# A change to a kernel

A Trainium2 kernel in Tile. Each change is traced through the code before it is run; then its result is given, and at the end why.

## The inputs

From the reference program:

~~~python
D_MODEL = 1024
BATCH = 1
SEQ = 128
DEPTH = 2
DEC_BATCH = 1
DEC_SEQ = 512
PAST_LEN = 128
GRID_W = 64
D_MIX = D_MODEL
M_HEADS = 4
M_DK = 32
M_DV = 64
G_HEADS = 4
G_DK = 32
G_DV = 64
G_RANK = 16
G_TAU = 16.0
A_HEADS = 8
A_DNOPE = 64
A_DROPE = 32
A_DV = 64
A_DQ = 256
A_DC = 128
A_SCALE = (A_DNOPE + A_DROPE) ** -0.5
CHUNK = 64
Q_BLOCK = 128
ROPE_BASE = 10000.0
FFN_HIDDEN = ((8 * D_MODEL + 3 * 256 - 1) // (3 * 256)) * 256
ALPHA = (2 * DEPTH) ** 0.25
BETA = (8 * DEPTH) ** -0.25
IN_SPLITS = (M_HEADS * M_DK, M_HEADS * M_DK, M_HEADS * M_DV, M_HEADS * M_DV, 4 * M_HEADS,
             G_HEADS * G_DK, G_HEADS * G_DK, G_HEADS * G_DV, G_HEADS * G_DV, 2 * G_RANK,
             A_DQ, A_DC, A_DROPE)
IN_COLS = sum(IN_SPLITS)
kernel_name = 'hybrid_mlstm_gla_mla_diffusion_step'
~~~

The reference program's inputs, by name, type and shape:

~~~text
x_prompt: float32 [1, 128, 1024]
x_sample: float32 [1, 512, 1024]
state_mlstm_C: float32 [1, 2, 2, 4, 32, 64]
state_mlstm_n: float32 [1, 2, 2, 4, 32]
state_mlstm_m: float32 [1, 2, 2, 4]
state_gla_S: float32 [1, 2, 2, 4, 32, 64]
cache_mla_ckv: float32 [1, 2, 128, 128]
cache_mla_krope: float32 [1, 2, 128, 32]
c: float32 [1, 1024]
c_ctx: float32 [1024]
w_ada: float32 [2, 1024, 6144]
b_ada: float32 [2, 6144]
w_in: float32 [2, 1024, 2000]
m_gate_b: float32 [2, 16]
m_norm_g: float32 [2, 256]
g_w2: float32 [2, 2, 16, 128]
g_b2: float32 [2, 2, 128]
g_norm_g: float32 [2, 256]
a_q_norm_g: float32 [2, 256]
a_kv_norm_g: float32 [2, 128]
a_w_uq: float32 [2, 256, 768]
a_w_ukv: float32 [2, 128, 1024]
w_out: float32 [2, 1024, 1024]
ln1_g: float32 [2, 1024]
ln1_b: float32 [2, 1024]
w_ffn_gate: float32 [2, 1024, 2816]
w_ffn_up: float32 [2, 1024, 2816]
w_ffn_down: float32 [2, 2816, 1024]
ln2_g: float32 [2, 1024]
ln2_b: float32 [2, 1024]
~~~

## The kernel

This version passes the check below. Parts that the changes do not touch are left out, as marked.

~~~python
import numpy as np
import concourse.bass as bass
import concourse.tile as tile
from concourse import mybir
F32 = mybir.dt.float32
F32R = mybir.dt.float32r
U8 = mybir.dt.uint8
AF = mybir.ActivationFunctionType
ALU = mybir.AluOpType
AX = mybir.AxisListType
PSUM = bass.MemoryType.PSUM
DRAM = bass.MemoryType.DRAM
L = 2
D = 1024
NT = 5
FF = 2816
NM = FF // 128
# ... lines 18 to 24 stand in the diff
GO = (0, 256)
EXP_LN_SET = 6
def tcol(t):
    return (0, t * 128) if t < 2 else (1, (t - 2) * 128)
def build(nc, tc, I, O, dbg=None, layers=L, stop=None):
    V, S, P, T = nc.vector, nc.scalar, nc.gpsimd, nc.tensor
    def dma(out, in_):
        return nc.sync.dma_start(out=out, in_=in_)
    def pool(name, bufs=1, **kw):
        return tc.tile_pool(name=name, bufs=bufs, reuse_waits="tile", **kw)
    def act(out, in_, f, **kw):
        return S.activation(out=out, in_=in_, func=f, **kw)
    def tt(out, a, b, op, e=V):
        return e.tensor_tensor(out=out, in0=a, in1=b, op=op)
    def ts(out, a, s1, s2, o0, o1=None, e=V):
        if o1 is None:
            return e.tensor_scalar(out, a, s1, None, op0=o0)
        return e.tensor_scalar(out, a, s1, s2, op0=o0, op1=o1)
    def stt(out, a, s, b, o0, o1, e=V):
        return e.scalar_tensor_tensor(out=out, in0=a, scalar=s, in1=b, op0=o0, op1=o1)
    def mm(out, lhsT, rhs, start=True, stop=True):
        return T.matmul(out, lhsT, rhs, start=start, stop=stop)
    def mm3(out, a, b, start, stop):
        mm(out, a[0], b[0], start, False)
        mm(out, a[0], b[1], False, False)
        mm(out, a[1], b[0], False, stop)
    def show(name, ap):
        if dbg is not None:
            dbg(name, ap)
    def load_set(k):
        return S.add_instruction(mybir.InstLoadActFuncSet(name=nc.get_next_instruction_name(), act_func_set_id=k))
    ADD, SUB, MUL, MAX, MIN = ALU.add, ALU.subtract, ALU.mult, ALU.max, ALU.min
    from contextlib import ExitStack
    top = ExitStack()
# ... lines 59 to 73 stand in the diff
        r = raw()
        dma(r[:, :n] if len(src.shape) == 2 else
            r[:, :n].rearrange("p (a b) -> p a b", a=src.shape[1]), src)
        h = wp.tile([128, 1024], F32R, tag="wh", bufs=SPL, name="wh")
        l = wp.tile([128, 1024], F32R, tag="wl", bufs=SPL, name="wl")
        act(h[:, :n], r[:, :n], AF.Copy)
        tt(l[:, :n], r[:, :n], h[:, :n].bitcast(F32), SUB)
# ... lines 81 to 87 stand in the diff
    lvm = cst.tile([128, 5, 32], U8, name="lvm")
    lvf = raw("lvf")[:, :160].rearrange("p (a b) -> p a b", a=5)
    dma(lvf, I["c_lvm"])
    V.tensor_copy(lvm, lvf)
    dg2 = cst.tile([128, 32], F32, name="dg2")
    dma(dg2, I["c_dg2"])
# ... lines 94 to 107 left out
    act(scT[:, :, 0:2], cT, AF.Silu)
    tc.keep_in_program_order(load_set(EXP_LN_SET))
    grow = dram.tile([L, 2, 2, 1024], F32, name="grow")
    xsp = dram.tile([NT, 128, 1024], F32, name="xsp")
    modT = {}
    def ada(l, grp):
# ... lines 114 to 120 stand in the diff
                r = raw()
                dma(r, I["w_ada"][l, k * 128:(k + 1) * 128, grp * 2048 + hf * 1024: grp * 2048 + (hf + 1) * 1024])
                rs.append(r)
# ... lines 124 to 138 stand in the diff
        parts = {0: ((0, 0), (1, 2)), 1: ((2, 2),), 2: ((3, 0),)}[grp]
        for part, j0 in parts:
            V.tensor_copy(mt[:, part].rearrange("p (j b) c -> p b j c", j=2), trv[:, :, j0:j0 + 2, 0:2])
        if grp:
# ... lines 143 to 148 stand in the diff
        A = cst.tile([128, 8, 2], F32, tag="affA", bufs=2, name="affA")
        B = cst.tile([128, 8, 2], F32, tag="affB", bufs=2, name="affB")
        sh, sc = mt[:, 2 * which], mt[:, 2 * which + 1]
        ts(A, sc, 1.0, None, ADD)
        if ln is None:
            V.tensor_copy(B, sh)
        else:
            g = cst.tile([128, 2, 8], F32, tag="lnfm", bufs=2, name="lnfm")
            dma(g, I["ln_fm"][ln[0], :, 2 * ln[1]:2 * ln[1] + 2, :])
            gg = g[:, 0].unsqueeze(2).to_broadcast([128, 8, 2])
# ... lines 159 to 163 left out
    def hT_tiles():
        return [(hp.tile([128, 8, GN[g]], F32R, tag=f"h{g}", name=f"h{g}"),
                 hp.tile([128, 8, GN[g]], F32R, tag=f"l{g}", name=f"l{g}")) for g in range(2)]
    def to_hT(z, t, AB, hT, tmp_pool):
        g, o = tcol(t)
        c = 0 if t == 0 else 1
        A, B = AB
        for hf in range(2):
            tr = pb("hTt")
            for j in range(4):
                k = hf * 4 + j
                T.transpose(tr[:, j * 128:(j + 1) * 128], z[:, k * 128:(k + 1) * 128], ident)
# ... lines 176 to 182 stand in the diff
    def rstd_small(out, a, tp, eps, n):
        pr = a.shape[0]
        ae = tp.tile([128, n], F32, tag=f"rs_a{n}", bufs=2, name="rs_a")[:pr]
        y = tp.tile([128, n], F32, tag=f"rs_y{n}", bufs=2, name="rs_y")[:pr]
        t1 = tp.tile([128, n], F32, tag=f"rs_t{n}", bufs=2, name="rs_t")[:pr]
        ts(ae, a, eps, None, ADD)
        act(y, ae, AF.Ln)
        act(y, y, AF.Exp, scale=-0.5)
        tt(t1, y, y, MUL)
        stt(t1, t1, -0.5, ae, MUL, MUL)
        stt(out, t1, 1.5, y, ADD, MUL)
# ... lines 194 to 205 stand in the diff
        kg = pp.tile([128, 640], F32, name="kg")
        gv = pp.tile([128, NT, 256], F32, name="gv")
        gn = pp.tile([128, 512], F32, name="gn")
        dma(gn, I["gn"][l:l + 1, :].to_broadcast([128, 512]))
        b2 = pp.tile([128, 256], F32, name="b2")
        dma(b2, I["g_b2"][l:l + 1, :].to_broadcast([128, 256]))
# ... lines 212 to 218 stand in the diff
            for g in range(2):
                acc = pa("acc")
                h, lo = hT[g]
# ... lines 222 to 238 stand in the diff
        km = mp.tile([128, 640], F32, name="km")
        v1 = mp.tile([128, NT, 4, 65], F32, name="v1")
        P.memset(v1[:, :, :, 64:65], 1.0)
# ... lines 242 to 251 stand in the diff
        F_, I_ = row("rowF"), row("rowI")
        P.memset(F_, 0.0)
        P.memset(I_, 0.0)
        gb = mp.tile([64, 2], F32, name="gbias")
        dma(gb, I["gbias"][l])
        fl = lambda a: a.rearrange("p a b -> p (a b)")
        for dst, src, r in ((I_, 96, 0), (F_, 100, 0), (I_, 104, 32), (F_, 108, 32)):
# ... lines 259 to 264 left out
        act(e_, e_, AF.Ln, bias=1.0)
# ... lines 266 to 280 left out
        mo = mp.tile([64, NT], F32, name="mo")
# ... lines 282 to 309 left out
        for i, (src, sc) in enumerate(((I_, -1.0), (e_, KSC), (eg, 1.0))):
            tr = pb("tokT")
# ... lines 312 to 333 left out
        for t in range(NT):
            tr = pb("kT")
# ... lines 336 to 358 left out
        mouts = {}
        ssq = pp.tile([128, NT, 2, 4], F32, name="ssq")
        for t in range(NT):
# ... lines 362 to 374 left out
            for p in range(2):
                sq = pq("qk")
# ... lines 377 to 396 left out
            tt(hs, hr[:, 0, :, 0:64], hr[:, 1, :, 0:64], ADD)
            mean = mp.tile([128, 4], F32, tag="mean", bufs=2, name="mean")
            V.tensor_reduce(mean, hs, AX.X, ADD)
            ts(mean, mean, -1.0 / 64, None, MUL)
            hc = mouts[t] = pp.tile([128, 4, 64], F32, tag="hc", bufs=NT, name="hc")
            tt(hc, hs, mean.unsqueeze(2).to_broadcast([128, 4, 64]), ADD)
# ... lines 403 to 412 stand in the diff
        Stt = {}
        for d in range(2):
            for j in range(1, 5):
                Stt[d, j] = gp.tile([128, 256], F32, name=f"S{d}{j}")
                if j == 1:
# ... lines 418 to 424 stand in the diff
            z = pb("z")
            mm(z[:, :256], misc[64:96, c], gw2[64:96, :])
            zb = gp.tile([128, 256], F32, tag="zb", bufs=2, name="zb")
            ze = gp.tile([128, 256], F32, tag="ze", bufs=2, name="ze")
            tt(zb, z[:, :256], b2, ADD)
            stt(ze, zb, -1.0, zb, MUL, MIN)
            act(ze, ze, AF.Exp)
            act(ze, ze, AF.Ln, bias=1.0)
            stt(zb, zb, 0.0, ze, MIN, SUB)
            lgh = gp.tile([128, 256], F32R, tag="lgh", bufs=2, name="lgh")
            lgl = gp.tile([128, 256], F32R, tag="lgl", bufs=2, name="lgl")
# ... lines 436 to 442 stand in the diff
                    mm(ep[:, :384], lgh[:, d * 128:(d + 1) * 128], w, True, False)
                    mm(ep[:, :384], lgl[:, d * 128:(d + 1) * 128], w, False, True)
                    act(Ed[:, 3 * s3:3 * s3 + 3], ep[:, :384].rearrange("p (a b) -> p a b", a=3), AF.Exp, scale=1.0 / 16)
                E.append(Ed)
            qh[t] = gp.tile([128, 2, 128], F32, tag="qh", bufs=NT, name="qh")
            kh[t] = gp.tile([128, 2, 128], F32, tag="kh", bufs=NT, name="kh")
            kx = gp.tile([128, 2, 128], F32, tag="kx", bufs=1, name="kx")
            for d in range(2):
                tt(kx[:, d], kg[:, c], E[d][:, 8], MUL)
                tt(qh[t][:, d], qg[:, c], E[d][:, 7], MUL)
            V.tensor_copy(totd[:, t, 0:1], E[0][:, 7, 127:128])
            V.tensor_copy(totd[:, t, 1:2], E[1][:, 7, 0:1])
            tr = pb("khT")
# ... lines 456 to 463 stand in the diff
                k_, q_ = kg[:, c], qg[:, c]
                tt(v(Xk[:, i], 0), v(E[0][:, i], 0), v(k_, 0), MUL, e=P)
                tt(v(Xk[:, i], 1), v(E[1][:, i], 1), v(k_, 1), MUL, e=P)
                tt(v(Xq[:, i], 1), v(E[0][:, i], 1), v(q_, 1), MUL)
                tt(v(Xq[:, i], 0), v(E[1][:, i], 0), v(q_, 0), MUL)
            A = At[t] = gp.tile([128, 4, 128], F32, tag="At", bufs=NT, name="At")
            for p in range(2):
# ... lines 471 to 488 left out
                tt(ac, lv[:, :, 256:288], dg2.unsqueeze(1).to_broadcast([128, 2, 32]), MUL)
                for i in range(5):
                    V.copy_predicated(ac, lvm[:, i].unsqueeze(1).to_broadcast([128, 2, 32]),
                                      lv[:, :, 96 + 32 * i:128 + 32 * i])
                for b in range(4):
                    o = slice(32 * b, 32 * b + 32)
# ... lines 495 to 500 stand in the diff
                t = pos2tile(d, j)
                U = pb("U2")
                mm(U[:, :256], kh[t][:, d], gv[:, t])
                for h in range(4):
                    r = slice(32 * h, 32 * h + 32)
                    cc = slice(64 * h, 64 * h + 64)
                    if j == 0:
                        V.tensor_copy(Sout[r, d], U[r, cc])
                    else:
# ... lines 510 to 526 stand in the diff
            if t:
                for d in range(2):
                    j = t if d == 0 else 5 - t
# ... lines 530 to 622 stand in the diff
        tt(krt, misc[32:64, 128:640], cs[32:64, 1], MUL)
        tt(kr[:, 256:768], kr[:, 256:768], krt, ADD)
        wuq = [wsplit(I["w_uq"][l, k]) for k in range(2)]
        def q_tile(m, evac):
            for g in range(2):
                acc = pa("qacc")
                c = slice(GO[g], GO[g] + GN[g])
                w = slice(m * 128, (m + 1) * 128)
                for k in range(2):
                    mm3(acc[:, :GN[g]], (wuq[k][0][:, w], wuq[k][1][:, w]), (cq[0][:, k, c], cq[1][:, k, c]), k == 0, k == 1)
# ... lines 633 to 639 stand in the diff
            tt(b[:, 128:640], b[:, 128:640], cs[:, 1], MUL)
            tt(a[:, 128:640], a[:, 128:640], b[:, 128:640], ADD)
        wkv = wsplit(I["w_ukv"][l])
        for kt in range(6):
            acc = pa("vacc")
# ... lines 645 to 651 stand in the diff
            Qh = [ap.tile([96, 640], F32, tag="Qh", bufs=3, name="Qh") for _ in range(2)]
            Kh = [ap.tile([96, 768], F32, tag="Kh", bufs=3, name="Kh") for _ in range(2)]
            def evq(acc, c):
                act(Qh[0][0:64, c], acc[0:64, :], AF.Copy, scale=ASC)
                act(Qh[1][0:64, c], acc[64:128, :], AF.Copy, scale=ASC)
            q_tile(p, evq)
            w = slice(p * 128, (p + 1) * 128)
            for cc in range(2):
                acc = pa("kacc")
# ... lines 661 to 668 left out
            Ps = {}
            for hh in range(2):
                h = 2 * p + hh
                for t in range(1, NT):
                    sp = pq("sp")
                    for cc in range(2):
# ... lines 675 to 681 stand in the diff
            sp = pb("spp")
            for hh in range(2):
                mm(sp[:, hh * 128:(hh + 1) * 128], Qh[hh][:, 0:128], Kh[hh][:, 0:128])
            nm = ap.tile([128, 2], F32, tag="nm2", bufs=2, name="nm2")
            V.tensor_reduce(nm, sp[:, 0:256].rearrange("p (a b) -> p a b", a=2), AX.X, MAX, negate=True)
            Pp = ap.tile([128, 256], F32, tag="Pp", bufs=2, name="Pp")
# ... lines 688 to 709 stand in the diff
            PTp = ap.tile([128, 256], F32, tag="PTp", bufs=2, name="PTp")
            V.tensor_copy(PTp, tr[:, 0:256])
            Op = pb("Op")
            for hh in range(2):
                h = 2 * p + hh
# ... lines 715 to 728 stand in the diff
            show(f"att{p}", on)
            for g in range(2):
                mh, ml = mixT[g]
                hsplit(mh[:, 4 + p], ml[:, 4 + p], on[:, GO[g]:GO[g] + GN[g]])
# ... lines 733 to 742 stand in the diff
            wh, wl = wsplit(src, 512 * len(ks))
            if ui >= tail:
                held.append((wh, wl, ks))
                continue
            for i, k in enumerate(ks):
                c = slice(512 * i, 512 * i + 512)
                for t in range(NT):
                    mm3(tl[t], lhs(k, t), (wh[:, c], wl[:, c]), k == 0, False)
        for t in range(NT):
            for wh, wl, ks in held:
                for i, k in enumerate(ks):
                    c = slice(512 * i, 512 * i + 512)
                    mm3(tl[t], lhs(k, t), (wh[:, c], wl[:, c]), k == 0, k == nk - 1)
            evac(tl[t], t)
    def norm_rows(fp, x, t, st):
        mv = fp.tile([128, 2], F32, tag="mv", bufs=2, name="mv")
# ... lines 759 to 767 stand in the diff
            dma(x[t], xsrc(t))
        def bcast_rows(n):
            gt = fp.tile([128, 2, 1024], F32, tag="grow", bufs=1, name="grow")
            for c in range(2):
                dma(gt[:, c], grow[l, n, c:c + 1].to_broadcast([128, 1024]))
            lw = fp.tile([128, 2, 1024], F32, tag="lrow", bufs=1, name="lrow")
# ... lines 774 to 776 left out
        def evac_to_x(gt, hf, first, stats):
            def f(acc, t):
                c = slice(hf * 512, hf * 512 + 512)
                tmp = fp.tile([128, 512], F32, tag="etmp", bufs=2, name="etmp")
                tt(tmp, acc, gt[:, 0 if t == 0 else 1, c], MUL)
                if first:
                    stt(x[t][:, c], x[t][:, c], ALPHA, tmp, MUL, ADD)
                else:
                    tt(x[t][:, c], x[t][:, c], tmp, ADD)
                if stats is not None:
                    V.bn_stats(stats[t][:, hf], x[t][:, c])
            return f
        gt, lw = bcast_rows(0)
        st = [fp.tile([128, 2, 6], F32, tag="st", bufs=NT, name="st") for t in range(NT)]
# ... lines 791 to 793 left out
        AB = affine(l, 1, (l, 0))
        hh = None
        for hf in range(2):
            units = [(I["w_out"][l, hf, u], (2 * u, 2 * u + 1)) for u in range(4)]
            b_form(units, lhs_mix, 8, evac_to_x(gt, hf, True, st))
        hh = hT_tiles()
# ... lines 800 to 806 left out
        gt, lw = bcast_rows(1)
        st = [fp.tile([128, 2, 6], F32, tag="st", bufs=NT, name="st") for t in range(NT)]
        m0 = 0
        for ci, nm_ in enumerate(CHUNKS):
            gT = {}
            for m in range(m0, m0 + nm_):
                wg = wsplit(I["w_gate"][l, m])
                wu = wsplit(I["w_up"][l, m])
# ... lines 815 to 833 stand in the diff
                return gT[m0 + k][0][:, t * 128:(t + 1) * 128], gT[m0 + k][1][:, t * 128:(t + 1) * 128]
            last = ci == len(CHUNKS) - 1
            for hf in range(2):
                units = []
                for u in range(0, nm_, 2):
                    ks = tuple(range(u, min(u + 2, nm_)))
# ... lines 840 to 843 left out
        if l + 1 < layers:
            AB = affine(l + 1, 0, (l, 1))
            hn = hT_tiles()
        for t in range(NT):
            norm_rows(fp, x[t], t, st[t])
# ... lines 849 to 882 stand in the diff
    W = np.zeros((128, 2, NSEG, 128), np.float32)
    tau = np.arange(128)[:, None]
    t = np.arange(128)[None, :]
    for i, h in enumerate(LEVELS):
# ... lines 887 to 895 left out
def _consts():
# ... lines 897 to 903 left out
    for lo, col in ((0, 0), (32, 127)):
# ... lines 905 to 917 left out
    for ax, pv in enumerate((pos // 64, pos % 64)):
        ang = pv.astype(f)[None, :] * inv[:, None]
        cc, ss = np.cos(ang).astype(f), np.sin(ang).astype(f)
# ... lines 921 to 924 left out
def layout(x):
# ... lines 926 to 933 left out
    mq, mk, mv, mo, mg, gq, gk, gv, gg, ga, acq, ackv, akr = np.split(w, sp, axis=2)
    sw = np.concatenate([np.arange(8, 16), np.arange(0, 8), np.arange(24, 32), np.arange(16, 24)])
    def mt(a):
        return a.reshape(L, 8, 128, a.shape[2]).transpose(0, 2, 1, 3).reshape(L, 128, -1)
    o["w_inA"] = np.stack([mt(a) for a in (acq[..., :128], acq[..., 128:], ackv, mq, mk, gq, gk)], 1)
    o["w_inM"] = mt(np.concatenate([akr, akr[..., sw], ga, mg], 2))
# ... lines 940 to 946 stand in the diff
    gb[:, 32:36, 0], gb[:, 32:36, 1] = b[:, 8:12], b[:, 12:16]
    o["gbias"] = gb
    o["gn"] = np.concatenate([x["m_norm_g"], x["g_norm_g"]], 1)
    w2 = np.zeros((L, 32, 256), f)
# ... lines 951 to 982 left out
OUTS = [("yp", (128, D)), ("ys", (512, D)), ("C", (L, 2, 4, 32, 64)), ("n", (L, 2, 4, 32)), ("m", (L, 2, 4)),
# ... lines 984 to 987 left out
def program(nc, arrays, **kw):
    I = {k: nc.dram_tensor(k, v.shape, mybir.dt.from_np(v.dtype), kind="ExternalInput").ap() for k, v in arrays.items()}
    O = {k: nc.dram_tensor("o_" + k, s, F32, kind="ExternalOutput").ap() for k, s in OUTS}
# ... lines 991 to 1003 left out
~~~

## The check

Each version is built for the chip and then run in the instruction-level simulator with its race detector on. The run must end, and the outputs must be finite and agree with the reference within bounds. A version can fail by a data race, a semaphore race, a deadlock, NaN or inf, wrong values, a read of memory that it has not written, or a refusal by the build. The simulator fills memory that was never written with NaN and refuses most reads of bytes that still belong to an earlier tile. Tile gives a tile its slot at its first write; tiles of one tag take their slots in the order in which the code first writes them, while other ready work may be reordered; a deadlock over slots is found when the kernel is built.

## Change 1, to the kernel above

~~~diff
--- before.py
+++ after.py
@@ -18,7 +18,7 @@
 ALPHA = (2 * L) ** 0.25
 KSC = 32 ** -0.5
 ASC = 96 ** -0.5
-CHUNKS = (8, 7, 7)
+CHUNKS = (11, 11)
 LEVELS = (64, 32, 16, 8, 4, 2, 1)
 NSEG = len(LEVELS) + 2
 GN = (256, 384)
@@ -59,15 +59,26 @@
     cst = top.enter_context(pool("cst"))
     wp = top.enter_context(pool("wp"))
     dram = top.enter_context(tc.tile_pool(name="dram", bufs=1, space=DRAM))
-    ps = top.enter_context(tc.tile_pool(name="ps", bufs=1, space=PSUM))
     hp = top.enter_context(pool("hp"))
+    ring = {}
+    def psum(name, **tags):
+        st = ExitStack()
+        p = st.enter_context(tc.tile_pool(name=name, bufs=1, space=PSUM, reuse_waits="tile"))
+        ring.clear()
+        for t, (n, w) in tags.items():
+            ring[t] = (p, n, w)
+        assert sum(n * w for n, w in tags.values()) <= 8
+        return st
+    def pt(t, name):
+        p, n, w = ring[t]
+        return p.tile([128, 512] if w == 1 else [128, w, 512], F32, tag=t, bufs=n, name=name)
     def pa(name="pa"):
-        return ps.tile([128, 512], F32, tag="a", bufs=2, name=name)
+        return pt("a", name)
     def pb(name="pb"):
-        return ps.tile([128, 512], F32, tag="b", bufs=2, name=name)
+        return pt("b", name)
     def pq(name="pq"):
-        return ps.tile([128, 2, 512], F32, tag="q", bufs=2, name=name)
-    RAW, SPL = 6, 4
+        return pt("q", name)
+    RAW, SPL = 4, 3
     def raw(name="raw"):
         return wp.tile([128, 1024], F32, tag="raw", bufs=RAW, name=name)
     def wsplit(src, n=1024):
@@ -81,7 +92,7 @@
         return h, l
     ident = cst.tile([128, 128], F32, name="ident")
     dma(ident, I["c_ident"])
-    ones = cst.tile([128, 128], F32, name="ones")
+    ones = cst.tile([128, 1], F32, name="ones")
     V.memset(ones, 1.0)
     maskT = cst.tile([128, 2, 128], F32, name="maskT")
     dma(maskT, I["c_mask"])
@@ -114,7 +125,7 @@
         if l not in modT:
             modT[l] = cst.tile([128, 4, 8, 2], F32, name=f"modT{l}")
         mt = modT[l]
-        acc = pa("ada")
+        acc = pt("c", "ada")
         for k in range(8):
             rs = []
             for hf in range(2):
@@ -124,15 +135,15 @@
             for j in range(4):
                 mm(acc[32 * j:32 * j + 32, :], scT[:, k, :], rs[j // 2][:, (j % 2) * 512:(j % 2) * 512 + 512],
                    k == 0, k == 7)
+            if k < 7:
+                yield
         bias = raw("adab")[:, :512]
         for j in range(4):
             dma(bias[32 * j:32 * j + 32, :],
-                I["b_ada"][l:l + 1, grp * 2048 + j * 512: grp * 2048 + (j + 1) * 512].partition_broadcast(32)
-                if False else
                 I["b_ada"][l:l + 1, grp * 2048 + j * 512: grp * 2048 + (j + 1) * 512].to_broadcast([32, 512]))
         rows = raw("adar")[:, :512]
         tt(rows, acc, bias, ADD)
-        tr = pb("adaT")
+        tr = pt("c", "adaT")
         for b in range(4):
             T.transpose(tr[:, b * 128:(b + 1) * 128], rows[:, b * 128:(b + 1) * 128], ident)
         trv = tr.rearrange("p (b j c) -> p b j c", b=4, j=4)
@@ -143,6 +154,7 @@
             j0 = 0 if grp == 1 else 2
             for j in range(2):
                 dma(grow[l, grp - 1, :, j * 512:(j + 1) * 512], rows[32 * (j0 + j):32 * (j0 + j) + 2, :])
+        yield
     lngb = {}
     def affine(l, which, ln):
         mt = modT[l]
@@ -176,7 +188,10 @@
             tmp = tmp_pool.tile([128, 4, 128], F32, tag="hTtmp", bufs=2, name="hTtmp")
             for j in range(4):
                 k = hf * 4 + j
-                ts(tmp[:, j], tr[:, j * 128:(j + 1) * 128], A[:, k, c:c + 1], B[:, k, c:c + 1], MUL, ADD)
+                if j % 2:
+                    act(tmp[:, j], tr[:, j * 128:(j + 1) * 128], AF.Identity, scale=A[:, k, c:c + 1], bias=B[:, k, c:c + 1])
+                else:
+                    ts(tmp[:, j], tr[:, j * 128:(j + 1) * 128], A[:, k, c:c + 1], B[:, k, c:c + 1], MUL, ADD)
             h, l = hT[g]
             act(h[:, hf * 4:hf * 4 + 4, o:o + 128], tmp, AF.Copy)
             tt(l[:, hf * 4:hf * 4 + 4, o:o + 128], tmp, h[:, hf * 4:hf * 4 + 4, o:o + 128].bitcast(F32), SUB)
@@ -194,12 +209,15 @@
     def hsplit(h, l, src):
         act(h, src, AF.Copy)
         tt(l, src, h.bitcast(F32), SUB)
-    def mixer(l, hT):
+    def mixer(l, hT, adas, pm0):
+        pm = pm0 if l == 0 else psum(f"ps_m{l}", q=(1, 2), a=(2, 1), b=(4, 1))
         lat = ExitStack()
         pr = lat.enter_context(pool(f"lat{l}", side="right"))
         acq = [pr.tile([128, 640], F32, name=f"acq{i}") for i in range(2)]
         akv = pr.tile([128, 640], F32, name="akv")
         misc = pr.tile([112, 640], F32, name="misc")
+        cq = (pr.tile([128, 2, 640], F32R, name="cqh"), pr.tile([128, 2, 640], F32R, name="cql"))
+        ckv = (pr.tile([128, 768], F32R, name="ckvh"), pr.tile([128, 768], F32R, name="ckvl"))
         persist = ExitStack()
         pp = persist.enter_context(pool(f"persist{l}"))
         qg = pp.tile([128, 640], F32, name="qg")
@@ -212,7 +230,11 @@
         gw2 = pp.tile([96, 256], F32, name="gw2")
         dma(gw2[64:96, :], I["g_w2"][l])
         ksc = pp.tile([128, 8], F32, name="ksc")
-        def a_tile(src, M, evac, n=1024):
+        def weave(n):
+            for _ in range(n):
+                next(adas, None)
+        def a_tile(src, M, evac, n=1024, wv=0):
+            weave(wv)
             wh, wl = wsplit(src, n)
             wh = wh[:, :n].rearrange("p (k m) -> p k m", k=8)
             wl = wl[:, :n].rearrange("p (k m) -> p k m", k=8)
@@ -222,17 +244,20 @@
                 for k in range(8):
                     mm3(acc[:M, :GN[g]], (wh[:, k], wl[:, k]), (h[:, k], lo[:, k]), k == 0, k == 7)
                 evac(acc[:M, :GN[g]], slice(GO[g], GO[g] + GN[g]))
-        def b_half(hf, evac):
-            ws = [wsplit(I["w_inB"][l, hf, u]) for u in range(4)]
+        def b_quarter(q, evac, wv=0):
+            ws = []
+            for u in range(2):
+                weave(wv)
+                ws.append(wsplit(I["w_inB"][l, q, u]))
             for t in range(NT):
                 g, o = tcol(t)
                 h, lo = hT[g]
                 acc = pa("accB")
                 for k in range(8):
-                    wh, wl = ws[k // 2]
-                    c = slice((k % 2) * 512, (k % 2) * 512 + 512)
-                    mm3(acc, (h[:, k, o:o + 128], lo[:, k, o:o + 128]), (wh[:, c], wl[:, c]), k == 0, k == 7)
-                evac(acc, t)
+                    wh, wl = ws[k // 4]
+                    c = slice((k % 4) * 256, (k % 4) * 256 + 256)
+                    mm3(acc[:, :256], (h[:, k, o:o + 128], lo[:, k, o:o + 128]), (wh[:, c], wl[:, c]), k == 0, k == 7)
+                evac(acc[:, :256], t)
         m1 = ExitStack()
         mp = m1.enter_context(pool(f"ml{l}"))
         qm = mp.tile([128, 640], F32, name="qm")
@@ -242,10 +267,7 @@
         a_tile(I["w_inM"][l], 112, lambda a, c: act(misc[:, c], a, AF.Copy), n=8 * 112)
         a_tile(I["w_inA"][l, 3], 128, lambda a, c: act(qm[:, c], a, AF.Copy))
         a_tile(I["w_inA"][l, 4], 128, lambda a, c: act(km[:, c], a, AF.Copy))
-        def ev0(acc, t):
-            act(v1[:, t, :, 0:64], acc[:, 0:256].rearrange("p (h v) -> p h v", h=4), AF.Copy)
-            V.tensor_copy(gv[:, t, :], acc[:, 256:512])
-        b_half(0, ev0)
+        b_quarter(0, lambda acc, t: act(v1[:, t, :, 0:64], acc.rearrange("p (h v) -> p h v", h=4), AF.Copy))
         R = [64, NT, 128]
         def row(name):
             return mp.tile(R, F32, name=name)
@@ -403,10 +425,11 @@
             act(hs, hc, AF.Square)
             V.tensor_reduce(ssq[:, t, 0], hs, AX.X, ADD)
         m1.close()
+        b_quarter(1, lambda acc, t: act(gv[:, t, :], acc, AF.Copy), wv=4)
         def evs(dst, sc=1.0):
             return lambda a, c: act(dst[:, c], a, AF.Copy, scale=sc)
-        a_tile(I["w_inA"][l, 5], 128, evs(qg, KSC))
-        a_tile(I["w_inA"][l, 6], 128, evs(kg))
+        a_tile(I["w_inA"][l, 5], 128, evs(qg, KSC), wv=4)
+        a_tile(I["w_inA"][l, 6], 128, evs(kg), wv=4)
         g1 = ExitStack()
         gp = g1.enter_context(pool(f"gla{l}"))
         At, qh, kh = {}, {}, {}
@@ -418,7 +441,6 @@
                     dma(Stt[d, j], I["sinit"][l, d])
                 else:
                     P.memset(Stt[d, j], 0.0)
-        gate = gp.tile([128, NT, 512], F32, name="gate")
         totd = gp.tile([128, NT, 2], F32, name="totd")
         for t in (0, 1, 4, 2, 3):
             c = slice(t * 128, (t + 1) * 128)
@@ -436,7 +458,7 @@
             hsplit(lgh, lgl, zb)
             E = []
             for d in range(2):
-                Ed = gp.tile([128, NSEG, 128], F32, tag=f"E{d}", bufs=1, name=f"E{d}")
+                Ed = gp.tile([128, NSEG, 128], F32, tag=f"E{d}", bufs=2, name=f"E{d}")
                 for s3 in range(3):
                     ep = pb("ep")
                     w = wseg[:, d, s3 * 384:(s3 + 1) * 384]
@@ -456,8 +478,8 @@
             for d in range(2):
                 T.transpose(tr[:, d * 128:(d + 1) * 128], kx[:, d], ident)
             act(kh[t], tr[:, :256].rearrange("p (d x) -> p d x", d=2), AF.Copy)
-            Xk = gp.tile([128, 7, 128], F32, tag="Xk", bufs=1, name="Xk")
-            Xq = gp.tile([128, 7, 128], F32, tag="Xq", bufs=1, name="Xq")
+            Xk = gp.tile([128, 7, 128], F32, tag="Xk", bufs=2, name="Xk")
+            Xq = gp.tile([128, 7, 128], F32, tag="Xq", bufs=2, name="Xq")
             for i, hw in enumerate(LEVELS):
                 def v(a, half):
                     return a.rearrange("p (n s h) -> p n s h", s=2, h=hw)[:, :, half]
@@ -495,6 +517,50 @@
                     ob = slice(32 * (b ^ 1), 32 * (b ^ 1) + 32)
                     act(A[o, hs2, ob], lv[o, :, 64:96], AF.Copy)
                     P.tensor_copy(A[o, hs2, o], ac[o])
+        a_tile(I["w_inA"][l, 0], 128, evs(acq[0]), wv=4)
+        a_tile(I["w_inA"][l, 1], 128, evs(acq[1]), wv=4)
+        a_tile(I["w_inA"][l, 2], 128, evs(akv), wv=4)
+        agn = pr.tile([128, 3], F32, name="agn")
+        dma(agn, I["agn"][l])
+        def sqt(src):
+            a = pr.tile([128, 640], F32, tag="sq2", bufs=1, name="sq2")
+            act(a, src, AF.Square)
+            return a
+        ssp = pa("ssp")
+        for i, src in enumerate((acq[0], acq[1], akv)):
+            a = sqt(src)
+            for t in range(NT):
+                mm(ssp[:, 5 * i + t:5 * i + t + 1], a[:, t * 128:(t + 1) * 128], ones[:, 0:1])
+        ra_ = pr.tile([128, 10], F32, name="ra_")
+        V.tensor_copy(ra_[:, 0:5], ssp[:, 0:5])
+        tt(ra_[:, 0:5], ra_[:, 0:5], ssp[:, 5:10], ADD)
+        ts(ra_[:, 0:5], ra_[:, 0:5], 1.0 / 256, None, MUL)
+        ts(ra_[:, 5:10], ssp[:, 10:15], 1.0 / 128, None, MUL)
+        rr = pr.tile([128, 10], F32, name="rr")
+        rstd_small(rr, ra_, pr, 1e-6, 10)
+        def scaled(dst, src, g, cc):
+            for t0, n in ((0, 4), (4, 1)):
+                R_ = pa("Rb")
+                for i in range(n):
+                    T.transpose(R_[:, i * 128:(i + 1) * 128],
+                                rr[:, cc + t0 + i:cc + t0 + i + 1].to_broadcast([128, 128]), ident)
+                c = slice(t0 * 128, (t0 + n) * 128)
+                stt(dst[:, c], src[:, c], g, R_[:, :n * 128], MUL, MUL)
+        for i in range(2):
+            scaled(acq[i], acq[i], agn[:, i:i + 1], 0)
+            hsplit(cq[0][:, i], cq[1][:, i], acq[i])
+        scaled(akv, akv, agn[:, 2:3], 5)
+        nc_ = pr.tile([128, 128], F32, name="nc_")
+        dma(nc_, I["ckvT"][l])
+        for dst, src in ((slice(0, 128), akv[:, 0:128]), (slice(128, 256), nc_), (slice(256, 768), akv[:, 128:640])):
+            hsplit(ckv[0][:, dst], ckv[1][:, dst], src)
+        tr = pa("ckT")
+        T.transpose(tr[:, 0:128], akv[:, 0:128], ident)
+        T.transpose(tr[:, 128:160], misc[0:32, 0:128], ident[0:32, 0:32])
+        cko = pr.tile([128, 160], F32, name="cko")
+        V.tensor_copy(cko, tr[:, 0:160])
+        dma(O["ckv"][l], cko[:, 0:128])
+        dma(O["kr"][l], cko[:, 128:160])
         Sout = gp.tile([128, 2, 64], F32, name="Sout")
         for j in range(0, 4):
             for d in range(2):
@@ -510,17 +576,6 @@
                         stt(Stt[d, j + 1][r, cc], Stt[d, j][r, cc], totd[r, t, d:d + 1], U[r, cc], MUL, ADD)
                 if j == 0:
                     dma(O["S"][l, d].rearrange("h d v -> (h d) v"), Sout[:, d])
-        def ev1(acc, t):
-            gt = gate[:, t]
-            e = gp.tile([128, 512], F32, tag="sge", bufs=2, name="sge")
-            act(e, acc, AF.Exp, scale=-1.0)
-            ts(e, e, 1.0, None, ADD)
-            V.reciprocal(gt, e)
-            tt(gt[:, 256:512], acc[:, 256:512], gt[:, 256:512], MUL)
-            tt(gt, gt, gn, MUL, e=P)
-        b_half(1, ev1)
-        mixT = hT_tiles()
-        show("gate", gate)
         gos = {}
         for t in range(NT):
             o = pb("go")
@@ -530,93 +585,58 @@
                     mm(o[:, :256], qh[t][:, d], Stt[d, j], d == 0, False)
             for h in range(4):
                 mm(o[:, 64 * h:64 * h + 64], At[t][:, h], gv[:, t, 64 * h:64 * h + 64], not t, not t or h == 3)
-            go = gos[t] = gp.tile([128, 4, 64], F32, tag="go", bufs=3, name="go")
+            go = gos[t] = gp.tile([128, 4, 64], F32, tag="go", bufs=NT, name="go")
             V.tensor_copy(go, o[:, :256].rearrange("p (h v) -> p h v", h=4))
-            sqr = gp.tile([128, 4, 64], F32, tag="sqr", bufs=2, name="sqr")
+            sqr = gp.tile([128, 4, 64], F32, tag="sqr", bufs=1, name="sqr")
             act(sqr, go, AF.Square)
             V.tensor_reduce(ssq[:, t, 1], sqr, AX.X, ADD)
             rs = gp.tile([128, 8], F32, tag="rs8", bufs=2, name="rs8")
             a8 = gp.tile([128, 8], F32, tag="a8", bufs=2, name="a8")
             ts(a8, ssq[:, t].rearrange("p a b -> p (a b)"), 1.0 / 64, None, MUL)
             rstd_small(rs, a8, gp, 1e-6, 8)
-            mx = gp.tile([128, 2, 4, 64], F32, tag="mx", bufs=2, name="mx")
-            tt(mx[:, 0], mouts[t], rs[:, 0:4].unsqueeze(2).to_broadcast([128, 4, 64]), MUL)
-            tt(mx[:, 1], go, rs[:, 4:8].unsqueeze(2).to_broadcast([128, 4, 64]), MUL)
-            mxf = mx.rearrange("p a h v -> p (a h v)")
-            tt(mxf, mxf, gate[:, t], MUL, e=P)
-            show(f"mix{t}", mxf)
+            for i, src in enumerate((mouts[t], go)):
+                tt(src, src, rs[:, 4 * i:4 * i + 4].unsqueeze(2).to_broadcast([128, 4, 64]), MUL)
+                tt(src, src, gn[:, i * 256:(i + 1) * 256].rearrange("p (h v) -> p h v", h=4), MUL, e=P)
+        mixs = {}
+        def evg(q):
+            def f(acc, t):
+                e = gp.tile([128, 256], F32, tag="sge", bufs=2, name="sge")
+                act(e, acc, AF.Exp, scale=-1.0)
+                ts(e, e, 1.0, None, ADD)
+                V.reciprocal(e, e)
+                if q:
+                    tt(e, acc, e, MUL)
+                src = (mouts[t], gos[t])[q].rearrange("p h v -> p (h v)")
+                tt(src, src, e, MUL)
+                show(f"mix{q}{t}", src)
+                mixs[q, t] = src
+            return f
+        b_quarter(2, evg(0), wv=4)
+        b_quarter(3, evg(1), wv=4)
+        weave(100)
+        mixT = hT_tiles()
+        for t in range(NT):
             tr = pb("mxT")
             for k in range(4):
-                T.transpose(tr[:, k * 128:(k + 1) * 128], mxf[:, k * 128:(k + 1) * 128], ident)
+                T.transpose(tr[:, k * 128:(k + 1) * 128], mixs[k // 2, t][:, (k % 2) * 128:(k % 2) * 128 + 128], ident)
             g, of = tcol(t)
             mh, ml = mixT[g]
             act(mh[:, 0:4, of:of + 128], tr.rearrange("p (k x) -> p k x", k=4), AF.Copy)
             tt(ml[:, 0:4, of:of + 128], tr.rearrange("p (k x) -> p k x", k=4),
                mh[:, 0:4, of:of + 128].bitcast(F32), SUB)
-        a_tile(I["w_inA"][l, 0], 128, evs(acq[0]))
-        a_tile(I["w_inA"][l, 1], 128, evs(acq[1]))
-        a_tile(I["w_inA"][l, 2], 128, evs(akv))
         g1.close()
         persist.close()
+        pm.close()
+        pm = psum(f"ps_a{l}", q=(2, 2), a=(1, 1), b=(2, 1), o=(1, 1))
         at = ExitStack()
         ap = at.enter_context(pool(f"att{l}"))
-        cq = (ap.tile([128, 2, 640], F32R, name="cqh"), ap.tile([128, 2, 640], F32R, name="cql"))
-        ckv = (ap.tile([128, 768], F32R, name="ckvh"), ap.tile([128, 768], F32R, name="ckvl"))
-        kr = ap.tile([32, 768], F32, name="kr")
         qr = [ap.tile([128, 640], F32, name=f"qr{r}") for r in range(2)]
         Vt = ap.tile([128, 6, 512], F32, name="Vt")
         sums = ap.tile([128, NT, 8], F32, name="sums")
-        lr = ExitStack()
-        gp = lr.enter_context(pool(f"lr{l}"))
-        agn = gp.tile([128, 3], F32, name="agn")
-        dma(agn, I["agn"][l])
-        sq2 = [gp.tile([128, 640], F32, tag="sq2", bufs=2, name="sq2") for _ in range(2)]
-        act(sq2[0], acq[0], AF.Square)
-        act(sq2[1], acq[1], AF.Square)
-        ssp = pb("ssp")
-        for t in range(NT):
-            c = slice(t * 128, (t + 1) * 128)
-            mm(ssp[:, t:t + 1], sq2[0][:, c], ones[:, 0:1], True, False)
-            mm(ssp[:, t:t + 1], sq2[1][:, c], ones[:, 0:1], False, True)
-        sq3 = gp.tile([128, 640], F32, tag="sq2", bufs=2, name="sq3")
-        act(sq3, akv, AF.Square)
-        for t in range(NT):
-            c = slice(t * 128, (t + 1) * 128)
-            mm(ssp[:, 5 + t:6 + t], sq3[:, c], ones[:, 0:1])
-        ra_ = gp.tile([128, 10], F32, name="ra_")
-        ts(ra_[:, 0:5], ssp[:, 0:5], 1.0 / 256, None, MUL)
-        ts(ra_[:, 5:10], ssp[:, 5:10], 1.0 / 128, None, MUL)
-        rr = gp.tile([128, 10], F32, name="rr")
-        rstd_small(rr, ra_, gp, 1e-6, 10)
-        Rq = pq("Rq")
-        Rk = pq("Rk")
-        for t in range(NT):
-            for Rx, cc in ((Rq, t), (Rk, 5 + t)):
-                dst = Rx[:, 0, t * 128:(t + 1) * 128] if t < 4 else Rx[:, 1, 0:128]
-                T.transpose(dst, rr[:, cc:cc + 1].to_broadcast([128, 128]), ident)
-        nq = gp.tile([128, 640], F32, name="nq")
-        for src, Rx, gi, (dh, dl) in ((acq[0], Rq, 0, (cq[0][:, 0], cq[1][:, 0])),
-                                      (acq[1], Rq, 1, (cq[0][:, 1], cq[1][:, 1]))):
-            stt(nq[:, 0:512], src[:, 0:512], agn[:, gi:gi + 1], Rx[:, 0, :], MUL, MUL)
-            stt(nq[:, 512:640], src[:, 512:640], agn[:, gi:gi + 1], Rx[:, 1, 0:128], MUL, MUL)
-            hsplit(dh, dl, nq)
-        nk = gp.tile([128, 768], F32, name="nk")
-        dma(nk[:, 128:256], I["ckvT"][l])
-        stt(nk[:, 0:128], akv[:, 0:128], agn[:, 2:3], Rk[:, 0, 0:128], MUL, MUL)
-        stt(nk[:, 256:640], akv[:, 128:512], agn[:, 2:3], Rk[:, 0, 128:512], MUL, MUL)
-        stt(nk[:, 640:768], akv[:, 512:640], agn[:, 2:3], Rk[:, 1, 0:128], MUL, MUL)
-        hsplit(ckv[0], ckv[1], nk)
-        tr = pb("ckT")
-        T.transpose(tr[:, 0:128], nk[:, 0:128], ident)
-        T.transpose(tr[:, 128:160], misc[0:32, 0:128], ident[0:32, 0:32])
-        cko = gp.tile([128, 160], F32, name="cko")
-        V.tensor_copy(cko, tr[:, 0:160])
-        dma(O["ckv"][l], cko[:, 0:128])
-        dma(O["kr"][l], cko[:, 128:160])
-        cs = gp.tile([128, 2, 512], F32, name="cs")
+        kr = ap.tile([32, 768], F32, name="kr")
+        cs = ap.tile([128, 2, 512], F32, name="cs")
         dma(cs, I["c_rope"])
-        kr = pr.tile([32, 768], F32, name="kr")
-        krt = gp.tile([32, 512], F32, name="krt")
+        krt = pr.tile([128, 640], F32, tag="sq2", bufs=1, name="krt")[0:32, 0:512]
         V.tensor_copy(kr[:, 0:128], misc[0:32, 0:128])
         dma(kr[:, 128:256], I["krT"][l])
         tt(kr[:, 256:768], misc[0:32, 128:640], cs[0:32, 0], MUL)
@@ -633,7 +653,7 @@
                 evac(acc[:, :GN[g]], c)
         for r in range(2):
             a = qr[r]
-            b = gp.tile([128, 640], F32, tag="qsw", bufs=1, name="qsw")
+            b = pr.tile([128, 640], F32, tag="sq2", bufs=1, name="qsw")
             q_tile(4 + r, evs(a, ASC))
             q_tile(6 + r, evs(b, ASC))
             tt(a[:, 128:640], a[:, 128:640], cs[:, 0], MUL)
@@ -645,7 +665,6 @@
             c = slice(kt * 128, (kt + 1) * 128)
             mm3(acc, (ckv[0][:, c], ckv[1][:, c]), (wkv[0][:, 512:1024], wkv[1][:, 512:1024]), True, True)
             act(Vt[:, kt], acc, AF.Copy)
-        lr.close()
         am = ExitStack()
         ap = am.enter_context(pool(f"am{l}"))
         for p in range(4):
@@ -675,7 +694,7 @@
                         mm(sp[:, cc, 0:320], Qh[hh][:, t * 128:(t + 1) * 128], Kh[hh][:, 128 + cc * 320:448 + cc * 320])
                     nm = ap.tile([128, 1], F32, tag="nm", bufs=4, name="nm")
                     V.tensor_reduce(nm, sp[:, :, 0:320], AX.XY, MAX, negate=True)
-                    Pt = ap.tile([128, 640], F32, tag="Pt", bufs=9, name="Pt")
+                    Pt = ap.tile([128, 640], F32, tag="Pt", bufs=10, name="Pt")
                     act(Pt.rearrange("p (a b) -> p a b", a=2), sp[:, :, 0:320], AF.Exp, bias=nm,
                         accum_out=sums[:, t, h:h + 1])
                     Ps[hh, t] = Pt
@@ -688,22 +707,23 @@
             for hh in range(2):
                 act(Pp[:, hh * 128:(hh + 1) * 128], sp[:, hh * 128:(hh + 1) * 128], AF.Exp, bias=nm[:, hh:hh + 1],
                     accum_out=sums[:, 0, 2 * p + hh:2 * p + hh + 1])
-            O_ = pa("O")
+            O_ = pt("o", "O")
+            def ptile(hh, kt):
+                tr = pb("PT")
+                for t in range(1, NT):
+                    T.transpose(tr[:, (t - 1) * 128:t * 128], Ps[hh, t][:, kt * 128:(kt + 1) * 128], ident)
+                PT = ap.tile([128, 512], F32, tag="PT", bufs=8, name="PT")
+                if kt % 2:
+                    V.tensor_copy(PT, tr)
+                else:
+                    act(PT, tr, AF.Copy)
+                return PT
+            PA = [ptile(0, kt) for kt in range(NT)]
             for kt in range(NT):
-                PTs = []
-                for hh in range(2):
-                    tr = pb("PT")
-                    for t in range(1, NT):
-                        T.transpose(tr[:, (t - 1) * 128:t * 128], Ps[hh, t][:, kt * 128:(kt + 1) * 128], ident)
-                    PT = ap.tile([128, 512], F32, tag="PT", bufs=4, name="PT")
-                    if hh:
-                        V.tensor_copy(PT, tr)
-                    else:
-                        act(PT, tr, AF.Copy)
-                    PTs.append(PT)
+                PB = ptile(1, kt)
                 for hh in range(2):
                     h = 2 * p + hh
-                    mm(O_[64 * hh:64 * hh + 64, :], Vt[:, 1 + kt, h * 64:(h + 1) * 64], PTs[hh], kt == 0, kt == NT - 1)
+                    mm(O_[64 * hh:64 * hh + 64, :], Vt[:, 1 + kt, h * 64:(h + 1) * 64], (PA[kt], PB)[hh], kt == 0, kt == NT - 1)
             tr = pb("PTp")
             for hh in range(2):
                 T.transpose(tr[:, hh * 128:(hh + 1) * 128], Pp[:, hh * 128:(hh + 1) * 128], ident)
@@ -715,14 +735,14 @@
                 mm(Op[64 * hh:64 * hh + 64, 0:128], Vt[:, 0, h * 64:(h + 1) * 64], PTp[:, hh * 128:(hh + 1) * 128])
             rec = ap.tile([128, NT, 2], F32, tag="rec", bufs=2, name="rec")
             V.reciprocal(rec, sums[:, :, 2 * p:2 * p + 2])
-            Rr = pq("Rr")
-            for t in range(NT):
-                dst = Rr[:, 0, t * 128:(t + 1) * 128] if t < 4 else Rr[:, 1, 0:128]
-                for hh in range(2):
-                    mm(dst[64 * hh:64 * hh + 64], rec[:, t, hh:hh + 1].to_broadcast([128, 64]), ident)
             Rs = ap.tile([128, 640], F32, tag="Rs", bufs=1, name="Rs")
-            act(Rs[:, 0:512], Rr[:, 0, :], AF.Copy)
-            act(Rs[:, 512:640], Rr[:, 1, 0:128], AF.Copy)
+            for t0, n in ((0, 4), (4, 1)):
+                Rr = pb("Rr")
+                for i in range(n):
+                    for hh in range(2):
+                        mm(Rr[64 * hh:64 * hh + 64, i * 128:(i + 1) * 128],
+                           rec[:, t0 + i, hh:hh + 1].to_broadcast([128, 64]), ident)
+                act(Rs[:, t0 * 128:(t0 + n) * 128], Rr[:, :n * 128], AF.Copy)
             on = ap.tile([128, 640], F32, tag="on", bufs=1, name="on")
             tt(on[:, 0:128], Op[:, 0:128], Rs[:, 0:128], MUL)
             tt(on[:, 128:640], O_, Rs[:, 128:640], MUL)
@@ -733,10 +753,10 @@
         am.close()
         at.close()
         lat.close()
+        pm.close()
         return mixT
     def b_form(units, lhs, nk, evac):
-        q1 = pq("accq")
-        tl = [pa("accd"), pa("accd"), q1[:, 0], q1[:, 1], pb("accd")]
+        tl = [pa("accd") for _ in range(NT)]
         tail = len(units) - 2
         held = []
         for ui, (src, ks) in enumerate(units):
@@ -759,9 +779,11 @@
         V.bn_aggr(mv, st)
         rs = fp.tile([128, 1], F32, tag="lrs", bufs=2, name="lrs")
         rstd_small(rs, mv[:, 1:2], fp, 1e-5, 1)
-        ts(x, x, mv[:, 0:1], rs, SUB, MUL)
+        nb = fp.tile([128, 1], F32, tag="lnb", bufs=2, name="lnb")
+        stt(nb, mv[:, 0:1], -1.0, rs, MUL, MUL)
+        act(x, x, AF.Identity, scale=rs, bias=nb)
     def tail_half(l, mixT, xsrc):
-        fs = ExitStack()
+        fs = psum(f"ps_f{l}", a=(6, 1), b=(2, 1))
         fp = fs.enter_context(pool(f"ffn{l}"))
         x = [fp.tile([128, 1024], F32, name=f"x{t}") for t in range(NT)]
         for t in range(NT):
@@ -815,19 +837,22 @@
                 gh = fp.tile([128, 640], F32R, tag="gh", bufs=max(CHUNKS) + 1, name="gh")
                 gl = fp.tile([128, 640], F32R, tag="gl", bufs=max(CHUNKS) + 1, name="gl")
                 gT[m] = (gh, gl)
+                def gu(acc, w, g):
+                    for k in range(8):
+                        c = slice(k * 128, (k + 1) * 128)
+                        mm3(acc[:, :GN[g]], (w[0][:, c], w[1][:, c]), (hh[g][0][:, k], hh[g][1][:, k]), k == 0, k == 7)
+                sgs = []
+                for g in range(2):
+                    pg = pa("pg")
+                    gu(pg, wg, g)
+                    sg = fp.tile([128, 384], F32, tag="sg", bufs=4, name="sg")
+                    act(sg[:, :GN[g]], pg[:, :GN[g]], AF.Silu)
+                    sgs.append(sg)
                 for g in range(2):
                     n = GN[g]
-                    pg = pa("pg")
-                    pu = pb("pu") if m % 2 else None
-                    if pu is None:
-                        pqt = pq("pu")
-                        pu = pqt[:, 0]
-                    for acc, w in ((pg, wg), (pu, wu)):
-                        for k in range(8):
-                            c = slice(k * 128, (k + 1) * 128)
-                            mm3(acc[:, :n], (w[0][:, c], w[1][:, c]), (hh[g][0][:, k], hh[g][1][:, k]), k == 0, k == 7)
-                    sg = fp.tile([128, 384], F32, tag="sg", bufs=2, name="sg")
-                    act(sg[:, :n], pg[:, :n], AF.Silu)
+                    pu = pa("pu")
+                    gu(pu, wu, g)
+                    sg = sgs[g]
                     tt(sg[:, :n], sg[:, :n], pu[:, :n], MUL)
                     hsplit(gh[:, GO[g]:GO[g] + n], gl[:, GO[g]:GO[g] + n], sg[:, :n])
             def lhs_g(k, t):
@@ -849,34 +874,44 @@
             if l + 1 < layers:
                 to_hT(x[t], t, AB, hn, fp)
         for t in range(NT):
-            e = P if l + 1 < layers else V
-            tt(x[t], x[t], lw[:, 0], MUL, e=e)
-            tt(x[t], x[t], lw[:, 1], ADD, e=e)
+            end = l + 1 == layers
+            tt(x[t], x[t], lw[:, 0], MUL, e=V if end and t > 2 else P)
+            tt(x[t], x[t], lw[:, 1], ADD, e=V if end and t > 3 else P)
             if l + 1 < layers:
                 dma(xsp[t], x[t])
             else:
                 dma(O["yp"] if t == 0 else O["ys"][(t - 1) * 128:t * 128, :], x[t])
         fs.close()
         return hn if l + 1 < layers else None
-    ada(0, 0)
+    def xin(t):
+        return I["xp"] if t == 0 else I["xs"][(t - 1) * 128:t * 128, :]
+    pm = psum("ps_m0", q=(1, 2), a=(2, 1), c=(1, 1), b=(3, 1))
+    for _ in ada(0, 0):
+        pass
     AB = affine(0, 0, None)
     hT = hT_tiles()
     sp0 = ExitStack()
     p0 = sp0.enter_context(pool("p0"))
-    def xin(t):
-        return I["xp"] if t == 0 else I["xs"][(t - 1) * 128:t * 128, :]
+    xT = p0.tile([128, 8, 640], F32, name="xT")
     for t in range(NT):
-        r = raw()
+        r = p0.tile([128, 1024], F32, tag="xrow", bufs=3, name="xrow")
         dma(r, xin(t))
-        to_hT(r, t, AB, hT, p0)
+        for hf in range(2):
+            tr = pb("hTt")
+            for j in range(4):
+                k = hf * 4 + j
+                T.transpose(tr[:, j * 128:(j + 1) * 128], r[:, k * 128:(k + 1) * 128], ident)
+            trv = tr.rearrange("p (j x) -> p j x", j=4)
+            act(xT[:, 4 * hf:4 * hf + 4, t * 128:(t + 1) * 128], trv, AF.Copy)
+    for k in range(8):
+        for c, cs in ((0, slice(0, 128)), (1, slice(128, 640))):
+            ts(xT[:, k, cs], xT[:, k, cs], AB[0][:, k, c:c + 1], AB[1][:, k, c:c + 1], MUL, ADD)
+        for g in range(2):
+            hsplit(hT[g][0][:, k], hT[g][1][:, k], xT[:, k, GO[g]:GO[g] + GN[g]])
     sp0.close()
-    ada(0, 1)
-    ada(0, 2)
+    adas = (None for a in ((0, 1), (0, 2)) + tuple((1, i) for i in range(3 if layers > 1 else 0)) for _ in ada(*a))
     for l in range(layers):
-        mixT = mixer(l, hT)
-        if l + 1 < layers:
-            for grp in range(3):
-                ada(l + 1, grp)
+        mixT = mixer(l, hT, adas if l == 0 else iter(()), pm if l == 0 else None)
         hT = tail_half(l, mixT, xin if l == 0 else (lambda t: xsp[t]))
     top.close()
 def _wseg():
@@ -940,7 +975,8 @@
     def halves(a):
         n = a.shape[1] // 256
         return a.reshape(L, n, 2, 128, 2, 512).transpose(0, 4, 1, 3, 2, 5).reshape(L, 2, n, 128, 1024)
-    o["w_inB"] = halves(np.concatenate([mv, gv, mo, gg], 2))
+    o["w_inB"] = np.stack([a.reshape(L, 2, 4, 128, 256).transpose(0, 1, 3, 2, 4).reshape(L, 2, 128, 1024)
+                           for a in (mv, gv, mo, gg)], 1)
     gb = np.zeros((L, 64, 2), f)
     b = x["m_gate_b"]
     gb[:, 0:4, 0], gb[:, 0:4, 1] = b[:, 0:4], b[:, 4:8]
~~~

### Trace

1. The hunks, in order:
 - CHUNKS (8,7,7)→(11,11).
 - One PSUM pool becomes one per phase, with tags a, b, q, c, o; RAW 6→4, SPL 4→3.
 - `ones` narrows to [128,1].
 - `ada` becomes a generator on tag c, woven into the mixer.
 - `to_hT` and `norm_rows` move work to ScalarE.
 - `b_half` becomes `b_quarter`, with a new `w_inB` layout.
 - Gate math moves after the GLA outputs; E, Xk, Xq get bufs 2, go gets NT.
 - Latent normalisation moves into the mixer phase, in pool `pr`.
 - Attention PT, O and Rr are regrouped.
 - `b_form` takes five `a` banks; the FFN gate/up order changes.
 - Start-up transposes all rows into `xT`.

2. PSUM banks. ps_m0: 2+2+1+3=8. ps_m1: 2+2+4=8. ps_a: 4+1+2+1=8. ps_f: 6+2=8. The assertion holds with equality. `pm.close()` precedes `psum(f"ps_a{l}"...)`, and the second `pm.close()` precedes `fs = psum(...)`. Each phase's printed tags are in its ring: ps_f uses a and b only, attention uses q, a, b, o, and `c` is used only while ps_m0 is open.

3. Do all `ada` steps finish before ps_m0 closes? Each `ada` yields 7+1=8 times; five groups give 40. Weaves: b_quarter(1) 8, w_inA 5 and 6 8, w_inA 0–2 12, b_quarter(2) and (3) 16, total 44. `weave(100)` drains any rest. Layer 1 gets `iter(())`, so `pt("c")` is not reached there.

4. Tag c has one slot. `acc` is written from k=0 to 7 and read by `tt(rows, acc, bias, ADD)`; only then is `tr` written, and its last reader is the `V.tensor_copy(mt...)`. The next group's `acc` follows. Nothing between needs a later c tile. The four column blocks of `acc` lie in separate quadrants, so `k == 0` clears only its own; interleaved mixer matmuls use other banks. No cycle.

5. `raw` with four slots: two `rs` per k are consumed by matmuls before the yield; `bias` and `rows` finish within one resume. None is held across a yield.

6. SPL=3. Attention holds `wuq` (2) and `wkv` (1) over all four p: exactly three, with no further wsplit printed there. `b_form` holds two and streams the third. FFN wg and wu take two. It is tight, but each request is met.

7. hp has one slot per tag. `mixT` is first written after `weave(100)`, when all `a_tile` and `b_quarter` readers of hT already stand earlier in the code. `hn` follows all `gu` reads of hh. This is safer than the earlier order.

8. `w_inB`: each matrix becomes (L,2,4,128,256)→(0,1,3,2,4)→(L,2,128,1024), stacked to [L,4,2,...]. Row block k sits in u=k//4, columns (k%4)*256, matching `ws[k // 4]` and `c`. k=0, 5, 7 give (0,0), (1,256), (1,768). Quarters are mv, gv, mo, gg: v1, gv, sigmoid branch and silu branch agree. `gv` is filled before the At and U products.

9. Gates. Formerly (h·rs)·(sigmoid·gn); now h·rs·gn then ·sigmoid, with `tt(e, acc, e, MUL)` for q=1. `gos` has NT slots, so all five live to the transposes; `hc` has NT too. The VectorE multiply has one PSUM input; the P multiply is SBUF only, as PSUM is barred to GpSimd by the Trainium skill's PSUM page.

10. Latent norm. `ssp` gets 15 single-matmul columns, each starting and stopping. A later start clears the bank's bits, but the Trainium skill's PSUM page says bits, not data, are cleared, and no column accumulates. ra_ = ssp[0:5]+ssp[5:10], /256; ssp[10:15]/128. `scaled` uses cc 0 for acq and 5 for akv, in pieces 0–511 and 512–639. ckv is assembled as 128 + cache 128 + 512. `cko` reads the normalised akv, as nk was.

11. sq2 has one slot: three squares, then `krt`, then two `qsw`. Each is dead before the next is written (`krt` after the kr add). `krt` is sliced [0:32,0:512], written before read. `kr` and `cs` are in the at pool, still open.

12. Attention b with 2 banks: does `Op` block `Rr`? Op holds one; the first Rr takes the other and its `act` frees it for the second. Even if the second waited for Op's slot, `tt(on[:, 0:128], Op, ...)` needs only Rs[:,0:128], from the first act. PT has 8: five PA plus three; the fourth PB waits for PA[0], read at kt=0. Ps needs 8 of 10 Pt. O_ has its own bank.

13. FFN: gT needs 11 of 12 slots per chunk; the second chunk's tiles wait for the first chunk's b_form readers, which precede them. Units are pairs to 8,9, then (10,). m0=11 is odd, as 15 was already. b_form's five `a` tiles fit six; the second half-pass waits on evacuations of the first, which do not depend on it. sg: 2 per m of 4.

14. ScalarE Identity with pointer scale and bias: x·rs+(−mean·rs) equals (x−mean)·rs; `nb` is written just before. `to_hT` likewise. `xT` covers every tile t before the per-k affine; column 0–127 uses c=0, the rest c=1, matching GO/GN.

15. SBUF in the GLA phase, bytes: wp 40960, hp 40960, pr about 30900, pp about 19650, gp about 79750, cst about 13000: near 225200. The same count for the passing version gives about 223500 (wp 57344, pr 13312, gp 78720), already above 208 KiB. So that version's limit is not 212992 bytes; 229376 would leave about 4 KiB. Growth is about 1.7 KB, and lines 471–488 are left out, so the total cannot be formed. Attention shrinks slightly (about 218600 against 219500); the FFN is near 208300, up about 1.5 KB.

16. Left-out lines: the mLSTM body's use of `pq` (now one slot) and any other use of `ones` cannot be seen. The printed `sq = pq("qk")` is one tile per p. No fault follows from print.

17. Weighing: the riskiest new access is the woven `acc` on tag c inside a phase-limited pool, closed by `weave(100)` before `pm.close()`. The residual risks are SBUF space and the single q slot. The forecast is that the version passes.

Verdict before the run: it passes the check (chance of passing: 76 in 100).

### Result

The version passed the check.

## Why change 1 passed

A near version deadlocked:

~~~text
DeadlockException: Deadlock detected!
Tile sq2_3093 (needed by I-3094, InstActivation from kernel.py::36) is waiting for a slot of tag 'sq2' (without tag= or offset=, a tile's tag is its name) of pool 'lat0' (bufs=1); all of that tag's slots are held by sq2_3091.
Tile affA_13482 (needed by I-13484, InstTensorScalarPtr from kernel.py::41) is waiting for a slot of tag 'affA' (without tag= or offset=, a tile's tag is its name) of pool 'cst' (bufs=2); all of that tag's slots are held by affA_4891, affA_9080.
[cut]
~~~

From that version to this one:

~~~diff
--- before.py
+++ after.py
@@ -528,12 +528,13 @@
             return a
         ssp = pa("ssp")
-        for i, (srcs, off) in enumerate(((acq, 0), ([akv], 5))):
-            sq = [sqt(a) for a in srcs]
+        for i, src in enumerate((acq[0], acq[1], akv)):
+            a = sqt(src)
             for t in range(NT):
-                for j, a in enumerate(sq):
-                    mm(ssp[:, off + t:off + t + 1], a[:, t * 128:(t + 1) * 128], ones[:, 0:1], j == 0, j == len(sq) - 1)
+                mm(ssp[:, 5 * i + t:5 * i + t + 1], a[:, t * 128:(t + 1) * 128], ones[:, 0:1])
         ra_ = pr.tile([128, 10], F32, name="ra_")
-        ts(ra_[:, 0:5], ssp[:, 0:5], 1.0 / 256, None, MUL)
-        ts(ra_[:, 5:10], ssp[:, 5:10], 1.0 / 128, None, MUL)
+        V.tensor_copy(ra_[:, 0:5], ssp[:, 0:5])
+        tt(ra_[:, 0:5], ra_[:, 0:5], ssp[:, 5:10], ADD)
+        ts(ra_[:, 0:5], ra_[:, 0:5], 1.0 / 256, None, MUL)
+        ts(ra_[:, 5:10], ssp[:, 10:15], 1.0 / 128, None, MUL)
         rr = pr.tile([128, 10], F32, name="rr")
         rstd_small(rr, ra_, pr, 1e-6, 10)
~~~

The most fragile place is the single `sq2` slot: `a = pr.tile([128, 640], F32, tag="sq2", bufs=1, name="sq2")`. In the passing code each source is finished before the next one is squared. `a = sqt(src)` is followed by five matmuls into that source's own columns, `ssp[:, 5 * i + t:5 * i + t + 1]`, each with the default start and stop. The slot can therefore free before the next square writes it. The two acq sums are added afterwards by `tt(ra_[:, 0:5], ra_[:, 0:5], ssp[:, 5:10], ADD)`.

The near version ran `sq = [sqt(a) for a in srcs]`, two tiles alive at once for acq. Its matmuls alternated between them in one accumulation per column. The first tile's read for t=1 then stood after the second tile's read for t=0, which could not run without the slot. The message names this: sq2_3093, needed by InstActivation I-3094, waits for the slot of pool 'lat0' held by sq2_3091. It does not name the matmuls. That their order on the shared `ssp` tile closed the cycle is likely. The affA line is likely a consequence of the stalled layer.

The rule, from the task's statement and the message: a one-slot tag cannot serve a tile whose predecessor still has readers waiting on it.

On a chip. No chip run of this version is shown, and a pass in the simulator leaves that open.

The trace in hindsight. The forecast was right. Step 11 met the deciding place, with step 10's "15 single-matmul columns". But step 11 closed it with "Each is dead before the next is written" and did not quote the matmul order that makes it so. Step 17 instead named the woven `acc` as riskiest. Step 14 is loose: "column 0–127 uses c=0, the rest c=1, matching GO/GN" is wrong, since the affine splits at 128 while GO splits at 256; the split follows `c = 0 if t == 0 else 1`. The counts recounted hold: 40 yields, 44 weaves, 8 banks per phase, 8 of 10 Pt, 11 of 12 gT slots. The pass settles the space total of step 15 and the left-out q uses of step 16.

To carry over. When a tile tag has one slot, check that all readers of each tile come before any reader of the next, especially where matmuls into one PSUM tile alternate between two such tiles.
